# A change to a kernel

A Trainium2 kernel in raw Bass. Each change is traced through the code before it is run; then its result is given, and at the end why.

## The inputs

From the reference program:

~~~python
D_MODEL = 1024
BATCH = 1
SEQ = 256
DEPTH = 2
N_A_LAYERS = max(1, DEPTH // 2)
N_B_LAYERS = DEPTH - N_A_LAYERS
D_RNN = 1536
N_RNN_BLOCKS = 16
RNN_BLOCK = D_RNN // N_RNN_BLOCKS
CONV_WIDTH = 4
RGLRU_C = 8.0
D_FF = -(-8 * D_MODEL // (3 * 256)) * 256
N_HEADS = 16
N_KV_GROUPS = 4
HEADS_PER_GROUP = N_HEADS // N_KV_GROUPS
D_QK = 96
D_V = 64
ROPE_DIMS = D_QK // 4
ROPE_THETA = 500000.0
CMP_BLOCK = 32
CMP_STRIDE = 16
CMP_HIDDEN = 256
SEL_BLOCK = 64
SEL_TOPK = 8
WINDOW = 512
Q_BLOCK = 128
N_BRANCH = 3
EPS = 1e-6
N_MIXERS = 2
N_A = (DEPTH + 1) // N_MIXERS
N_B = DEPTH // N_MIXERS
S5_WIDTH = D_MODEL
S5_GROUP = 16
S5_GROUPS = S5_WIDTH // S5_GROUP
S5_STATE = 64
S5_CHUNK = 128
S5_DT_MIN = 1e-3
S5_DT_MAX = 1e-1
N_HEADS_2 = 8
HEAD_DIM = D_MODEL // N_HEADS_2
ATTN_WIDTH = N_HEADS_2 * HEAD_DIM
MOBA_BLOCK = 256
MOBA_TOPK = 3
ROT_DIM = HEAD_DIM // 4
D_FF_2 = 2816
MACARON_WEIGHT = 0.5
_drawn_inputs = setup_inputs
def setup_inputs(seed=0):
    out = dict(first_inputs(seed))
    for name, value in second_inputs(seed + 1).items():
        if name != "x":
            out[name + "_2"] = value
    return out
def setup_inputs(seed=0):
    import zlib
    import numpy as np
    out = dict(_drawn_inputs(seed))
    spreads = {}
    factors = {'norm_g': 3.683,
     'a_conv_b': 3.6,
     'a_b_ra': 8.0,
     'a_b_ix': 8.0,
     'kv_norm_g': 8.0,
     'cmp_pos_k': 8.0,
     'cmp_pos_v': 3.093,
     'b_gate_bias': 8.0,
     'ffn_norm_2': 3.506,
     'mix_norm_2': 5.904,
     's5_a_re_2': 8.0,
     's5_b_re_2': 2.892,
     's5_b_im_2': 2.913,
     's5_c_re_2': 2.963,
     's5_c_im_2': 2.906,
     'moba_q_norm_2': 8.0,
     'moba_k_norm_2': 8.0}
    for name, (base, spread) in spreads.items():
        noise = np.random.default_rng([zlib.crc32(name.encode()), seed]).standard_normal(out[name].shape)
        drawn = base * np.exp(spread * noise) if base else spread * noise
        out[name] = __import__('jax').numpy.asarray(drawn.astype(out[name].dtype))
    for name, factor in factors.items():
        out[name] = (out[name] * factor).astype(out[name].dtype)
    return out
~~~

## The kernel

This version passes the check below. Parts that the changes do not touch are left out, as marked.

~~~python
from contextlib import ExitStack
import numpy as np
import concourse.bass as bass
import concourse.mybir as mybir
ALU = mybir.AluOpType
ACT = mybir.ActivationFunctionType
AX = mybir.AxisListType
F32 = mybir.dt.float32
F32R = mybir.dt.float32r
I32 = mybir.dt.int32
P = 128
T = 256
D = 1024
KT = D // P
# ... lines 15 to 19 left out
GT = 3
# ... lines 21 to 42 left out
ST = 32
CH = 64
LC = T // CH
POW = LC + 1
# ... lines 47 to 60 left out
def layer_plan():
    return [
        dict(kind="rglru", gain="norm_00", scale=1.0),
        dict(kind="ffn", gain="norm_01", scale=1.0),
        dict(kind="nsa", gain="kv", scale=1.0),
        dict(kind="ffn", gain="norm_11", scale=1.0),
        dict(kind="final", gain=None, scale=1.0),
        dict(kind="ffn", gain="ffn_00", scale=0.5),
        dict(kind="s5", gain="mix_0", scale=1.0),
        dict(kind="ffn", gain="ffn_01", scale=0.5),
        dict(kind="ffn", gain="ffn_10", scale=0.5),
        dict(kind="moba", gain="mix_1", scale=1.0),
        dict(kind="ffn", gain="ffn_11", scale=0.5),
# ... lines 74 to 82 left out
def number_phases(phases):
    units, at = [], {k: 0 for k in HALF}
    hg = 0
    for n, ph in enumerate(phases):
        ph["u0"] = len(units)
        ph["norm"] = ph["hw"] = n
        ph["hg"] = hg if ph["gain"] else None
        hg += ph["gain"] is not None
        ph["next"] = phases[n + 1]["gain"] if n + 1 < len(phases) else None
        ph["next_hg"] = hg
# ... lines 93 to 97 left out
    ffns, after = [], False
    for ph in phases:
# ... lines 100 to 102 left out
        after = after or ph["kind"] == "nsa"
    ffns[0]["prep"] = ffns[1]["tables"] = True
    return units
def two_blocks(nc, ins, out, phases):
    units = number_phases(phases)
    n_halves = 2 * len(units)
    with ExitStack() as ctx:
        def sem(name):
            return ctx.enter_context(nc.semaphore(name))
# ... lines 112 to 132 left out
        hg_hi = sb("hg_hi", [P, KT, T], F32R)
        hg_lo = sb("hg_lo", [P, KT, T], F32R)
# ... lines 135 to 143 left out
        rstd = sb("rstd", [P, T])
# ... lines 145 to 160 left out
        bank = [nc.alloc_psum_tensor(f"bank{b}", [P, 512], F32) for b in range(8)]
# ... lines 162 to 186 left out
        for ph in phases:
# ... lines 188 to 333 left out
        for ph in phases:
# ... lines 335 to 339 left out
        class Attention:
# ... lines 341 to 352 left out
            def step(self, n):
# ... lines 354 to 359 left out
            def o_tile(self, group, b):
                tiles = slice(2 * group, 2 * group + 2) if self.nsa else slice(4 * group, 4 * group + 4)
                return tiles, slice(P * b, P * b + P)
# ... lines 363 to 368 left out
        for ph in phases:
# ... lines 370 to 374 left out
        s5_ident = s5_par[:, 3 * ST + CH:3 * ST + CH + P]
# ... lines 376 to 384 left out
        bp_s = [prep.sb(f"bp{i}", [P, 2, 4, LC, 32]) for i in range(2)]
# ... lines 386 to 394 left out
        u_s = s5.sb("u_s", [P, KT, T])
        over_u4 = s5.at
        u4_s = s5.sb("u4_s", [P, KT, 4, CH])
# ... lines 398 to 401 left out
        s5_late = Region(over_u4, after_ffn)
        glu = s5_late.sb("glu", [P, 2, KT, T], F32R)
        out_hi, out_lo = glu[:, 0], glu[:, 1]
        sig_s = s5_late.sb("sig_s", [P, 2, 2, T])
        s5_par_in = sem("s5_par_in")
        turn_made = sem("turn_made")
        lam_made = sem("lam_made")
        powers_made = sem("powers_made")
        pool_step = sem("pool_step")
        cb_in = [sem(f"cb_in{i}") for i in range(2)]
        cp_made = sem("cp_made")
        bp_made = sem("bp_made")
        prep_done = sem("prep_done")
        ba_kept = sem("ba_kept")
        k_made = sem("k_made")
        ba_spilled = [sem(f"ba_spilled{i}") for i in range(2)]
        ca_spilled = [sem(f"ca_spilled{i}") for i in range(2)]
        k_spilled = [sem(f"k_spilled{i}") for i in range(2)]
        turns_pool = sem("turns_pool")
        abs_made = sem("abs_made")
        table_made = sem("table_made")
        ba_in = [sem(f"ba_in{i}") for i in range(3)]
        ca_in = [sem(f"ca_in{i}") for i in range(4)]
# ... lines 425 to 435 stand in the diff
        gated = sem("gated")
        outhi_made = sem("outhi_made")
        outlo_made = sem("outlo_made")
        ba_dram = nc.dram_tensor("s5_ba", (KT, P, 2 * 4 * P), F32, kind="Internal").ap()
        ca_dram = nc.dram_tensor("s5_ca", (KT, P, 2 * 4 * P), F32, kind="Internal").ap()
        k_dram = nc.dram_tensor("s5_kernel", (KT * P, P), F32, kind="Internal").ap()
        def z_banks(r):
            return (bank[0], bank[1]) if r % 2 == 0 else (bank[2], bank[3])
        def y_bank(r):
            return bank[(7, 4)[r % 2]]
        def by_chunk(x):
            return x.rearrange("p k (c s) -> p k c s", s=LC)
        block = ctx.enter_context(nc.Block())
        @block.sync
        def _(sp):
            def load(unit, it=0, row_step=0):
                kind, row = units[unit]
                size = 2 * HALF[kind]
                if unit >= RAW:
                    sp.wait_ge(lo_made, 2 * (unit - RAW) + 2 + 2 * row_step * it)
                src = ins[kind]
                if row_step:
                    src = src[bass.ds(row + row_step * it, 1)].rearrange("a p n -> p (a n)")
                else:
                    src = src[row]
# ... lines 461 to 483 left out
        def _(pool):
# ... lines 485 to 593 left out
            def s5_weights(ph):
# ... lines 595 to 605 left out
                for kt in range(KT):
                    i = kt % 2
                    tiles = slice(4 * kt, 4 * kt + 4)
# ... lines 609 to 621 left out
                    shape = [P, 4, LC - 1, 32]
                    b_re, b_im = (bp_s[i][:, part, :, 0:1, :].broadcast_to(shape) for part in range(2))
                    w_re, w_im = (w[:, tiles, :, None].broadcast_to(shape) for w in (lp_re, lp_im))
                    out_re, out_im = bp_s[i][:, 0, :, 1:LC, :], bp_s[i][:, 1, :, 1:LC, :]
                    tmp = prep_tmp[:, :, 0:LC - 1, :]
# ... lines 627 to 635 left out
            def load_m(r):
                k_rows = k_dram.rearrange("(a c) n -> c a n", c=32)
                for row in range(LC):
                    pool.dma_start(m_slot[r % 2][32 * row:32 * row + 32, :, 32 * (LC - 1 - row):P],
                                   k_rows[:, 8 * r:8 * r + 8, 0:32 * (row + 1)]).then_inc(m_in[r % 2], 16)
# ... lines 641 to 703 left out
        def _(act):
            act.dma_start(vec[:, :], ins["vec"]).then_inc(consts_in, 16)
            act.dma_start(h[:, :, :], ins["x"]).then_inc(x_in, 16)
            def split_hi(half, it=0):
# ... lines 708 to 714 left out
                act.activation(w_hi[s][:, 0:n], raw[r][:, c * n:(c + 1) * n], ACT.Copy).then_inc(hi_made, 1)
            def make_hg_hi(gain_name, m):
                act.activation(hg_hi[:, m, :], h[:, m, :], ACT.Copy, scale=gain(gain_name, m)).then_inc(hghi_made, 1)
# ... lines 718 to 738 left out
            def ffn_phase(ph):
                half0 = 2 * ph["u0"]
                pairs0 = PAIRS * ph["f"]
                def pair(p, it=0):
# ... lines 743 to 752 left out
                    act.activation(hid_hi[:, bass.ds(p * 2 * T + 4 * T * it, 2 * T)] if p else hid_hi[:, 0:2 * T],
                                   hid_f[:, :], ACT.Copy).then_inc(hidhi_made, 1)
# ... lines 755 to 767 left out
            def keep_weights(kt):
# ... lines 769 to 775 left out
                for part in range(2):
                    act.activation(ba_sb[i][:, part, :, :], bank[5 + part][:, :].rearrange("p (q n) -> p q n", q=4), ACT.Copy)\
# ... lines 778 to 782 left out
            def rglru_phase(ph):
                half0 = 2 * ph["u0"]
                def gates(g):
# ... lines 786 to 799 left out
                    if g == 0:
                        act.activation(minus_sp8[:, :], sp4[:, :], ACT.Copy, scale=-2.0).then_inc(rexp_made, 1)
                        act.wait_ge(rexp_made, 1)
                    for q in range(GT):
                        act.activation(rec_s[:, GT * g + q, :], r[:, q, :], ACT.Exp,
                                       scale=minus_sp8[:, GT * g + q:GT * g + q + 1]).then_inc(rexp_made, 1)
                    act.wait_ge(rexp_made, GT * g + GT + 1)
                    for q in range(GT):
                        act.activation(r[:, q, :], r[:, q, :], ACT.Tanh,
                                       scale=sp4[:, GT * g + q:GT * g + q + 1]).then_inc(tanh_made, 1)
                    act.wait_ge(tanh_made, GT * g + GT)
                    act.activation(rt[:, :, :], r[:, :, :], ACT.Sqrt).then_inc(rroot_made, 1)
                def hi_of_rec(g):
# ... lines 813 to 815 left out
                    act.activation(rec_hi[:, GT * g:GT * g + GT, :], rec_f(g), ACT.Copy).then_inc(rechi_made, 1)
                for j in range(2 * RT):
# ... lines 818 to 820 left out
                    if j > RT and j % 2:
# ... lines 822 to 824 left out
                        act.activation(y, y, ACT.Gelu_apprx_tanh).then_inc(y_made, 1)
# ... lines 826 to 833 left out
            def attention(att, after_first=None):
                def exps(n):
                    job, branch, group, b, keys = att.step(n)
# ... lines 837 to 841 left out
                def keep(n):
                    job, branch, group, b, keys = att.step(n)
# ... lines 844 to 847 left out
                    for kt in range(b + 1):
                        act.activation(att.prob_t[n % 2][:, kt, :, :], bank[5 + kt][:, :].rearrange("p (i q) -> p i q", i=4),
                                       ACT.Copy).then_inc(prob_kept, 1)
                def hi_of_o(job):
# ... lines 852 to 855 left out
                    act.activation(att.o_hi[:, tiles, tokens], bank[(7, 4)[job % 2]][:, 0:width].rearrange("p (a q) -> p a q", q=P),
                                   ACT.Copy).then_inc(ohi_made, 1)
# ... lines 858 to 867 left out
            def nsa_phase(ph):
                half0 = 2 * ph["u0"]
                base = proj_n["nsa"]
                def hi_of_blocks(dst, src, made):
                    act.wait_ge(blk_made, made)
                    act.activation(dst[:, :, :], src[:, :, :], ACT.Copy).then_inc(blkhi_made, 1)
                for j in range(52):
# ... lines 875 to 878 left out
                    if 2 <= j < 10:
                        act.activation(hq_hi[:, j - 2, :], h[:, j - 2, :], ACT.Copy, scale=gain("norm_10", j - 2)).then_inc(hqhi_made, 1)
# ... lines 881 to 884 left out
                    if j == 33:
                        for side in range(2):
                            act.wait_ge(half_used, half0 + 26 + 8 * side)
                            act.activation(hid_t[:, side, :], bank[side][0:NG * NC, 0:T], ACT.Gelu_apprx_tanh).then_inc(cmp_gelu, 1)
                    if j == 44:
                        s5_lambda()
                    if j >= 34 and j < 50 and j % 2:
                        u = (j - 34) // 2
                        act.wait_ge(proj_read, base + 11 + u + 1)
                        act.activation(qr_s[0:96, 2 * u:2 * u + 2, :], q_s[0:96, 2 * u:2 * u + 2, :], ACT.Copy).then_inc(q_copied, 1)
# ... lines 895 to 898 left out
                def compressed_probs():
                    for b in range(2):
                        act.wait_ge(pc_turned, b + 1)
                        act.activation(prob_c[:, b, :, :], bank[5 + b][:, :].rearrange("p (g q) -> p g q", g=NG), ACT.Copy).then_inc(pc_kept, 1)
                attention(Attention("nsa"), compressed_probs)
                project(ph, half0 + 52, 1)
            def moba_phase(ph):
                half0 = 2 * ph["u0"]
                for j in range(24):
# ... lines 908 to 911 left out
                    if j < 16 and j % 2:
# ... lines 913 to 915 left out
                            act.wait_ge(qkms_made, u - 1)
                        act.activation(qk_sq[u % 2][:, :, :], qk_f[u % 2][:, :, :], ACT.Square).then_inc(qksq_made, 1)
                        act.activation(qk_s[:, 2 * u:2 * u + 2, :], qk_f[u % 2][:, :, :], ACT.Copy,
                                       scale=gain("q_gain" if u < 4 else "k_gain", 0)).then_inc(q_copied, 1)
                    if j == 17:
                        act.wait_ge(qkms_made, 8)
                        act.activation(qk_rms[:, :, :], bank[5][:, 0:32].rearrange("p (b n) -> p b n", b=2), ACT.Sqrt,
                                       bias=eps[:, :], scale=float(D // P)).then_inc(qkrms_made, 1)
                attention(Attention("moba"))
                project(ph, half0 + 24, 1)
            def s5_lambda():
                act.wait_ge(turn_made, 1)
                act.wait_ge(pool_const, 3)
                act.activation(s5_lim[:, :], s5_turn[:, :], ACT.Sin, scale=TWO_PI).then_inc(lam_made, 1)
                act.activation(s5_lre[:, :], s5_tmp[:, :], ACT.Sin, scale=-TWO_PI, bias=half_pi[:, :]).then_inc(lam_made, 1)
            def s5_table():
                act.wait_ge(turns_pool, 1)
                act.activation(cos_t[:, :, :], sin_t[:, :, :], ACT.Abs).then_inc(abs_made, 1)
                act.wait_ge(abs_made, 1)
                act.activation(sin_t[:, :, :], sin_t[:, :, :], ACT.Sin, scale=TWO_PI).then_inc(table_made, 1)
                act.activation(cos_t[:, :, :], cos_t[:, :, :], ACT.Sin, scale=-TWO_PI, bias=half_pi[:, :]).then_inc(table_made, 1)
                act.activation(decay[:, :, 1:CH], mag4[:, :, None].broadcast_to([P, ST, CH - 1]), ACT.Copy).then_inc(table_made, 1)
            def s5_phase(ph):
                half0 = 2 * ph["u0"]
# ... lines 940 to 969 stand in the diff
                for mp in range(4):
                    split(12 + mp, 13 + mp)
                    act.wait_ge(half_used, half0 + 13 + mp)
                    if mp >= 2:
                        act.wait_ge(gated, mp - 1)
                    for mm in range(2):
                        act.activation(sig_s[:, mp % 2, mm, :], bank[GLU_BANKS[2 * mp + mm]][:, 0:T], ACT.Sigmoid).then_inc(glu_sig, 1)
                    act.wait_ge(gated, mp + 1)
                    act.activation(out_hi[:, 2 * mp:2 * mp + 2, :], u_s[:, 2 * mp:2 * mp + 2, :], ACT.Copy).then_inc(outhi_made, 1)
                project(ph, half0 + 16, 1)
            act.wait_ge(x_in, 16)
            act.wait_ge(consts_in, 16)
            for m in range(KT):
                make_hg_hi(phases[0]["gain"], m)
                if m == 0:
                    split_hi(0)
            for half in range(1, SPLIT):
                split_hi(half)
            for ph in phases:
                if ph["kind"] == "ffn":
                    ffn_phase(ph)
                elif ph["kind"] == "final":
                    root(ph["norm"])
# ... lines 993 to 1004 left out
        def _(dve):
# ... lines 1006 to 1013 left out
            def make_hg_lo(gain_name, hg, m):
                dve.wait_ge(hghi_made, KT * hg + m + 1)
                dve.scalar_tensor_tensor(hg_lo[:, m, :], h[:, m, :], gain(gain_name, m),
                                         hg_hi[:, m, :].bitcast(F32), ALU.mult, ALU.subtract).then_inc(hg_made, 1)
            def invert(norm):
                dve.wait_ge(rms_made, norm + 1)
                dve.reciprocal(rstd[:, :], rms[:, :]).then_inc(rstd_made, 1)
                dve.wait_ge(rstd_made, norm + 1)
            halves_added = [0]
            def twice(row):
                return row[:, None, :].broadcast_to([P, 2, T])
            def two(x):
                return x.rearrange("p (a t) -> p a t", a=2)
            def add_to_h(ph, m, psum):
                dve.scalar_tensor_tensor(h[:, m, :], psum[:, T:2 * T], ph["scale"], h[:, m, :], ALU.mult, ALU.add).then_inc(h_half, 1)
                halves_added[0] += 1
                dve.wait_ge(h_half, halves_added[0])
                dve.scalar_tensor_tensor(h[:, m, :], psum[:, 0:T], ph["scale"], h[:, m, :], ALU.mult, ALU.add)\
# ... lines 1032 to 1050 left out
            def ffn_phase(ph):
                half0 = 2 * ph["u0"]
                pairs0 = PAIRS * ph["f"]
                def pair(p, it=0):
# ... lines 1055 to 1061 left out
                    dve.tensor_tensor(two(gate_s[:, :]), two(gate[:, :]), twice(rstd), ALU.mult).then_inc(gate_scaled, 1)
# ... lines 1063 to 1065 left out
                    dve.tensor_tensor(two(up_s[:, :]), two(up[:, :]), twice(rstd), ALU.mult).then_inc(up_scaled, 1)
# ... lines 1067 to 1071 left out
                    at = bass.ds(p * 2 * T + 4 * T * it, 2 * T) if p else slice(0, 2 * T)
# ... lines 1073 to 1126 left out
            def rglru_phase(ph):
# ... lines 1128 to 1166 left out
                for j in range(2 * RT):
# ... lines 1168 to 1170 left out
                    if j < RT and j % 2:
# ... lines 1172 to 1177 left out
                        dve.tensor_tensor(xb[:, m % (2 * GT):m % (2 * GT) + 2, 4:4 + T], two(bank[m // 2 % 4][:, :]), twice(rstd),
                                          ALU.mult).then_inc(xb_made, 1)
                    if j > RT and j % 2:
                        u = (j - RT) // 2
                        dve.wait_ge(half_used, half0 + j + 1)
                        dve.tensor_tensor(y_gelu[:, 2 * u:2 * u + 2, :], two(bank[j // 2 % 4][:, :]), twice(rstd), ALU.mult)\
# ... lines 1184 to 1206 left out
            def attention(att, after_first=None):
                def mask(n):
                    job, branch, group, b, keys = att.step(n)
# ... lines 1210 to 1231 left out
                def factor(n):
                    job, branch, group, b, keys = att.step(n)
# ... lines 1234 to 1264 left out
            def nsa_phase(ph):
                half0 = 2 * ph["u0"]
                base = proj_n["nsa"]
                def blocks(dst, src, rows, col, groups, pos):
                    windows = src[rows].rearrange("p g (n j) -> p g n j", j=CS)
                    n_rows = rows.stop - rows.start
                    for part in range(2):
                        dve.tensor_tensor(
                            dst[rows, CS * part:CS * part + CS, col:col + groups * NC].rearrange("p j (g n) -> p j g n", g=groups),
                            windows[:, :, part:part + NC, :].rearrange("p g n j -> p j g n"),
                            pos[rows, CS * part:CS * part + CS][:, :, None, None].broadcast_to([n_rows, CS, groups, NC]), ALU.add)\
# ... lines 1276 to 1282 left out
                for j in range(52):
# ... lines 1284 to 1291 left out
                    if j < 14 and j % 2:
                        u = j // 2
                        rows = P if u == 2 else 96
                        dve.wait_ge(half_used, half0 + j + 1)
                        dve.tensor_tensor(targets[u], two(bank[u % 4][0:rows, :]), rstd[0:rows, None, :].broadcast_to([rows, 2, T]),
# ... lines 1297 to 1304 left out
                    if j == 7:
                        dve.wait_ge(tabs_in, 32)
                        dve.wait_ge(proj_read, base + 3)
                        blocks(blk_k, kc_raw, slice(0, P), 0, NG, na_small[:, 0:CB])
                    if j == 11:
                        dve.wait_ge(blklo_made, 1)
                        own(dve.memset(blk_v[:, :, :], 0.0))
                        for e in range(2):
                            blocks(blk_v, vc_raw, slice(64 * e, 64 * e + 64), 2 * NC * e, 2, na_small[:, CB:2 * CB])
# ... lines 1314 to 1329 left out
                    if j == 38:
# ... lines 1331 to 1334 left out
                        for i in range(4):
                            rows = slice(32 * i, 32 * i + 32)
                            dve.tensor_copy(vc_s[rows, :, i, :], bank[6][rows, 0:NG * 64].rearrange("p (g v) -> p g v", g=NG))\
                               .then_inc(cmp_kept, 1)
                    if j >= 34 and j < 50 and j % 2:
                        u = (j - 34) // 2
                        dve.wait_ge(half_used, half0 + j + 1)
                        dve.scalar_tensor_tensor(q_s[0:96, 2 * u:2 * u + 2, :], two(bank[u % 4][0:96, :]), 96.0 ** -0.5,
                                                 rstd[0:96, None, :].broadcast_to([96, 2, T]), ALU.mult, ALU.mult).then_inc(proj_read, 1)
# ... lines 1344 to 1350 left out
                dve.tensor_tensor(gate_f[:, :], bank[4][0:48, 0:T], rstd[0:48, :], ALU.mult).then_inc(logits_scaled, 1)
# ... lines 1352 to 1377 left out
            def moba_phase(ph):
                half0 = 2 * ph["u0"]
                for j in range(24):
# ... lines 1381 to 1384 left out
                    if j < 16 and j % 2:
# ... lines 1386 to 1389 left out
                        dve.tensor_tensor(qk_f[u % 2][:, :, :], two(bank[u % 4][:, :]), twice(rstd), ALU.mult).then_inc(qkf_made, 1)
# ... lines 1391 to 1401 left out
                for u in range(4):
# ... lines 1403 to 1405 left out
                    dve.tensor_tensor(k, k, two(bank[u][:, :]), ALU.mult).then_inc(k_scaled, 1)
# ... lines 1407 to 1451 left out
                         dve.tensor_copy(pc_re[:, :, 0], s5_kre[:, :]),
                         dve.tensor_scalar(pc_in[:, :, 0], s5_kim[:, :], -1.0, None, ALU.mult),
                         dve.tensor_tensor(mag4[:, :], s5_mag[:, :], s5_mag[:, :], ALU.mult)])
                several([dve.tensor_tensor(mag4[:, :], mag4[:, :], mag4[:, :], ALU.mult)])
                for n in range(2):
                    several([dve.tensor_tensor(lp_re[:, :, n + 1], lp_re[:, :, n], re, ALU.mult),
                             dve.tensor_tensor(t0, lp_im[:, :, n], im, ALU.mult),
                             dve.tensor_tensor(lp_im[:, :, n + 1], lp_re[:, :, n], im, ALU.mult),
                             dve.tensor_tensor(t1, lp_im[:, :, n], re, ALU.mult)])
                    several([dve.tensor_tensor(lp_re[:, :, n + 1], lp_re[:, :, n + 1], t0, ALU.subtract),
                             dve.tensor_tensor(lp_im[:, :, n + 1], lp_im[:, :, n + 1], t1, ALU.add)])
                for n in range(POW - 1):
                    several([dve.tensor_tensor(pc_re[:, :, n + 1], pc_re[:, :, n], re, ALU.mult),
                             dve.tensor_tensor(t0, pc_in[:, :, n], im, ALU.mult),
                             dve.tensor_tensor(pc_in[:, :, n + 1], pc_in[:, :, n], re, ALU.mult),
                             dve.tensor_tensor(t1, pc_re[:, :, n], im, ALU.mult)])
                    several([dve.tensor_tensor(pc_re[:, :, n + 1], pc_re[:, :, n + 1], t0, ALU.add),
                             dve.tensor_tensor(pc_in[:, :, n + 1], pc_in[:, :, n + 1], t1, ALU.subtract)])
                dve.tensor_copy(t0, mag4[:, :]).then_inc(powers_made, 1)
            def s5_phase(ph):
                half0 = 2 * ph["u0"]
                def split(a, b):
                    for j in range(a, b):
# ... lines 1475 to 1489 stand in the diff
                    z_re, z_im = (b[:, :].rearrange("p (a c) -> p a c", a=8) for b in z_banks(r))
                    h_re, h_im = h_s[r % 2][:, 0], h_s[r % 2][:, 1]
                    def flat(x):
                        return x.rearrange("p a c -> p (a c)")
                    if r == 0:
                        dve.wait_ge(table_made, 3)
                    dve.wait_ge(ba_used, 2 * r + 2)
                    dve.tensor_tensor(t[0], z_re, cos, ALU.mult).then_inc(z_read, 1)
                    dve.tensor_tensor(t[1], z_im, sin, ALU.mult).then_inc(z_read, 1)
                    dve.tensor_tensor(t[2], z_re, sin, ALU.mult).then_inc(z_read, 1)
                    dve.tensor_tensor(t[3], z_im, cos, ALU.mult).then_inc(z_read, 1)
                    dve.wait_ge(z_read, 4 * r + 4)
                    several([dve.tensor_tensor(t[0], t[0], t[1], ALU.add),
# ... lines 1503 to 1508 stand in the diff
                    several([dve.tensor_tensor(t[0], t[0], sin, ALU.mult),
                             dve.tensor_tensor(t[3], t[3], cos, ALU.mult)])
                    if r >= 2:
                        dve.wait_ge(ca_used, 2 * r - 2)
                    dve.tensor_tensor(h_re, t[1], t[2], ALU.subtract).then_inc(h_made, 1)
                    dve.tensor_tensor(h_im, t[0], t[3], ALU.add).then_inc(h_made, 1)
                    dve.wait_ge(h_made, 2 * r + 2)
                def lo_of_g(r):
                    dve.wait_ge(ghi_made, r + 1)
                    dve.tensor_tensor(hg_lo[:, 2 * r:2 * r + 2, :], u_s[:, 2 * r:2 * r + 2, :], hg_hi[:, 2 * r:2 * r + 2, :].bitcast(F32),
                                      ALU.subtract).then_inc(glo_made, 1)
# ... lines 1520 to 1537 stand in the diff
                split(11, 12)
                for mp in range(4):
                    dve.wait_ge(glu_sig, 2 * mp + 2)
                    uu = u_s[:, 2 * mp:2 * mp + 2, :]
                    dve.tensor_tensor(uu, uu, sig_s[:, mp % 2, :, :], ALU.mult).then_inc(gated, 1)
                    split(12 + mp, 13 + mp)
                    dve.wait_ge(outhi_made, mp + 1)
                    dve.tensor_tensor(out_lo[:, 2 * mp:2 * mp + 2, :], uu, out_hi[:, 2 * mp:2 * mp + 2, :].bitcast(F32), ALU.subtract)\
                       .then_inc(outlo_made, 1)
                project(ph, half0 + 16, 1)
            dve.wait_ge(x_in, 16)
            dve.wait_ge(consts_in, 16)
            for m in range(KT):
                make_hg_lo(phases[0]["gain"], 0, m)
                if m == 0:
                    split_lo(0)
            for half in range(1, SPLIT):
                split_lo(half)
            if phase_of("rglru"):
                softplus_lambda()
            for ph in phases:
                if ph["kind"] == "ffn":
                    ffn_phase(ph)
                elif ph["kind"] == "final":
                    invert(ph["norm"])
                    for m in range(KT):
                        dve.scalar_tensor_tensor(h[:, m, :], h[:, m, :], gain("final", m), rstd[:, :],
# ... lines 1565 to 1578 left out
        def _(pe):
# ... lines 1580 to 1594 left out
            def from_hg(half, psum, it=0, hg=None, cols=P):
                hi, lo = weights(half, it)
                for k in range(KT):
                    if hg is not None:
                        pe.wait_ge(hg_made, KT * hg + k + 1)
                    last = three_passes(psum, hi[:, k * cols:(k + 1) * cols], lo[:, k * cols:(k + 1) * cols],
                                        hg_hi[:, k, :], hg_lo[:, k, :], k == 0, k == KT - 1)
                last.then_inc(half_used, 1)
# ... lines 1603 to 1616 left out
            def ffn_phase(ph):
                half0 = 2 * ph["u0"]
                pairs0 = PAIRS * ph["f"]
                def pair(p, it=0):
                    half = half0 + 4 * p
                    for side in range(2):
# ... lines 1623 to 1626 left out
                        for c in range(2):
                            from_hg(half + 2 * side + c, psum[:, c * T:(c + 1) * T], it,
                                    hg=ph["hg"] if p == 0 and side == 0 and c == 0 else None)
# ... lines 1630 to 1667 left out
            def chunk_weights(kt):
# ... lines 1669 to 1674 left out
                for part in range(2):
                    for q in range(4):
                        pe.transpose(bank[5 + part][:, P * q:P * q + P], b[:, part, q, :, :].rearrange("p s n -> p (s n)"), s5_ident)
                for part in range(2):
                    for q in range(4):
                        last = pe.matmul(bank[7][32 * q:32 * q + 32, 0:P], b[:, part, q, 0, :],
                                         c[:, part, q, 0:LC, :].rearrange("p s n -> p (s n)"), start=part == 0, stop=part == 1)
                last.then_inc(prep_done, 1)
            def rglru_phase(ph):
# ... lines 1684 to 1700 left out
                for j in range(2 * RT):
# ... lines 1702 to 1707 left out
                    from_hg(half0 + j, bank[u % 4][:, j % 2 * T:(j % 2 + 1) * T], hg=ph["hg"] if j == 0 else None)
# ... lines 1709 to 1723 left out
            def token_major(half, side, psum):
                hi, lo = weights(half)
                for b in range(2):
                    t = slice(P * b, P * b + P)
                    for q in range(KT // 2):
                        k = side * (KT // 2) + q
                        w = slice(q * T, (q + 1) * T)
                        out_ap = psum[b][:, 0:T]
                        pe.matmul(out_ap, hg_hi[:, k, t], hi[:, w], start=k == 0, stop=False)
                        pe.matmul(out_ap, hg_lo[:, k, t], hi[:, w], start=False, stop=False)
                        last = pe.matmul(out_ap, hg_hi[:, k, t], lo[:, w], start=False, stop=k == KT - 1)
                last.then_inc(half_used, 1)
            def attention(att, score, pv, step_waits, after_first):
                def scores(n):
                    job, branch, group, b, keys = att.step(n)
# ... lines 1739 to 1745 left out
                def turn(n):
                    job, branch, group, b, keys = att.step(n)
# ... lines 1748 to 1763 left out
                def kept_at(att, n):
                    return kept0[0] + sum(att.step(x)[3] + 1 for x in range(n))
# ... lines 1766 to 1779 left out
            def nsa_phase(ph):
                half0 = 2 * ph["u0"]
                base = proj_n["nsa"]
                for j in range(18):
# ... lines 1784 to 1786 left out
                    if j in (4, 5):
                        from_hg(half0 + j, bank[u % 4][:, j % 2 * T:(j % 2 + 1) * T])
                    elif j < 14:
                        from_hg(half0 + j, bank[u % 4][0:96, j % 2 * T:(j % 2 + 1) * T], hg=ph["hg"] if j == 0 else None, cols=96)
# ... lines 1791 to 1794 left out
                for j in range(18, 26):
# ... lines 1796 to 1799 left out
                    for q in range(4):
                        tok = 4 * (j - 18) + q
                        w = slice(T * q, T * q + T)
# ... lines 1803 to 1805 left out
                for j in range(26, 34):
# ... lines 1807 to 1809 left out
                    for q in range(4):
                        tok = 4 * (j - 26) + q
                        w = slice(T * q, T * q + T)
# ... lines 1813 to 1878 left out
                def step_waits(n):
                    group = att.step(n)[2]
# ... lines 1881 to 1891 left out
            def moba_phase(ph):
# ... lines 1893 to 1900 left out
                for j in range(16):
# ... lines 1902 to 1904 left out
                    from_hg(half0 + j, bank[u % 4][:, j % 2 * T:(j % 2 + 1) * T], hg=ph["hg"] if j == 0 else None)
# ... lines 1906 to 1917 left out
                        mean_of_heads(7)
                att = Attention("moba")
                pe.wait_ge(tabs_in, 16 * (2 * ("nsa" in sub_n) + 1))
                pe.wait_ge(qkrstd_made, 1)
                pe.wait_ge(proj_read, proj_n["moba"] + 8)
                for u in range(4):
                    for c in range(2):
                        for b in range(2):
                            r = qk_rstd[:, b, 8 + 2 * u + c:9 + 2 * u + c].broadcast_to([P, P])
                            last = pe.matmul(bank[u][:, T * c + P * b:T * c + P * b + P], r, att.ident, start=True, stop=True)
                    last.then_inc(krs_made, 1)
                def score(branch, hd, b):
                    return qk_s[:, hd, P * b:P * b + P], qk_s[:, 8 + hd, :]
                def pv(psum, group, b, i):
                    hd = 4 * group + i
                    job = 2 * group + b
                    for kt in range(b + 1):
                        last = pe.matmul(psum[:, P * i:P * i + P], v_s[:, kt, P * hd:P * hd + P], att.prob_t[job % 2][:, kt, i, :],
                                         start=kt == 0, stop=kt == b)
                    return last
                attention(att, score, pv, lambda n: pe.wait_ge(k_scaled, 4), None)
                project(ph, half0 + 24, 1, 8, mo_o,
                        lambda k: pe.wait_ge(o_made, job_n["moba"] + 2 * (k // 4) + 2))
# ... lines 1941 to 1947 stand in the diff
                        pe.wait_ge(ba_in[kt % 3], 16 * (kt // 3 + 1))
                        for q in range(4):
                            at = slice(CH * (4 * (kt % 2) + q), CH * (4 * (kt % 2) + q) + CH)
                            for part in range(2):
# ... lines 1952 to 1962 stand in the diff
                            a = 4 * (kt % 2) + q
                            pe.matmul(y_bank(r)[:, CH * a:CH * a + CH], m_slot[r % 2][:, a, :], u4_s[:, kt, q, :], start=True, stop=False)
                            for part in range(2):
                                last = pe.matmul(y_bank(r)[:, CH * a + 1:CH * a + CH], ca_slot[kt % 4][:, part, q, :],
                                                 h_s[r % 2][:, part, a, 0:CH - 1], start=False, stop=part == 1)
                        last.then_inc(ca_used, 1)
                def gate_products(i, columns):
                    side, mp = divmod(i, 4)
                    hi, lo = weights(half0 + 8 + i)
                    for mm in columns:
                        m = 2 * mp + mm
                        if side == 0 and mm == columns[0]:
# ... lines 1975 to 1981 stand in the diff
                                pe.wait_ge(glo_made, k // 2 + 1)
                            w = slice((2 * kk + mm) * P, (2 * kk + mm + 1) * P)
                            last = three_passes(bank[GLU_BANKS[m]][:, 0:T], hi[:, w], lo[:, w], hg_hi[:, k, :], hg_lo[:, k, :],
# ... lines 1985 to 2011 stand in the diff
                pe.wait_ge(glu_sig, 8)
                project(ph, half0 + 16, 1, 8, glu,
                        lambda k: pe.wait_ge(outlo_made, k // 2 + 1))
            for ph in phases:
                if ph["kind"] == "ffn":
                    ffn_phase(ph)
                elif ph["kind"] == "final":
                    mean_square(ph["norm"])
                elif ph["kind"] == "rglru":
                    rglru_phase(ph)
                elif ph["kind"] == "nsa":
                    nsa_phase(ph)
                elif ph["kind"] == "moba":
                    moba_phase(ph)
                elif ph["kind"] == "s5":
                    s5_phase(ph)
def units_8(w):
    n = w.shape[1]
    return w.reshape(KT, P, n // 256, 2, P).transpose(2, 1, 3, 0, 4).reshape(n // 256, P, 2 * KT * P)
def units_k(w):
    kt = w.shape[0] // P
    return w.reshape(kt, P, D // P, P).transpose(2, 1, 0, 3).reshape(D // P, P, kt * P)
def units_cols(w, cols):
# ... lines 2035 to 2056 left out
def rotary_table(rows, half):
# ... lines 2058 to 2060 left out
    out = np.zeros((rows, 2 * T), np.float32)
# ... lines 2062 to 2075 left out
def rows_padded(a, rows=P):
    return np.concatenate([a, np.zeros((rows - a.shape[0],) + a.shape[1:], a.dtype)])
# ... lines 2078 to 2083 left out
def lay_out(i):
    gk, gv = NG * 96, NG * 64
    kv = i["kv_w"]
    k_cmp, v_cmp, k_sel, v_sel, k_win, v_win = np.split(kv, np.cumsum([gk, gv, gk, gv, gk]), axis=1)
# ... lines 2088 to 2137 left out
    starts = LC * np.arange(CH, dtype=np.float32)
# ... lines 2139 to 2158 left out
~~~

## The check

Each version is built for the chip and then run in the instruction-level simulator with its race detector on. The run must end, and the outputs must be finite and agree with the reference within bounds. A version can fail by a data race, a semaphore race, a deadlock, NaN or inf, wrong values, a read of memory that it has not written, or a refusal by the build. The simulator fills memory that was never written with NaN and refuses most reads of bytes that still belong to an earlier tile.

## Change 1, to the kernel above

~~~diff
--- before.py
+++ after.py
@@ -425,11 +425,15 @@
         m_in = [sem(f"m_in{i}") for i in range(2)]
         ba_used = sem("ba_used")
         ca_used = sem("ca_used")
+        u_made = sem("u_made")
         u4_made = sem("u4_made")
         z_read = sem("z_read")
         z_scanned = sem("z_scanned")
         h_made = sem("h_made")
+        u4_turned = sem("u4_turned")
         g_made = sem("g_made")
+        g_turned = sem("g_turned")
+        g_kept = sem("g_kept")
         ghi_made = sem("ghi_made")
         glo_made = sem("glo_made")
         glu_sig = sem("glu_sig")
@@ -940,30 +944,41 @@
                 def split(a, b):
                     for j in range(a, b):
                         split_hi(half0 + j + SPLIT)
+                def keep_chunk_rows(r):
+                    act.wait_ge(u4_turned, r + 1)
+                    act.activation(u4_s[:, 2 * r:2 * r + 2, :, :], y_bank(r)[:, :].rearrange("p (k q c) -> p k q c", k=2, q=4), ACT.Copy)\
+                       .then_inc(u4_made, 1)
                 def gelu(r):
                     act.wait_ge(ca_used, 2 * r + 2)
-                    y = y_bank(r)[:, :].rearrange("p (k q c) -> p k q c", k=2, q=4)
-                    for q in range(4):
-                        for step in range(LC):
-                            act.activation(by_chunk(u_s[32 * q:32 * q + 32, 2 * r:2 * r + 2, :])[:, :, :, step],
-                                           y[32 * step:32 * step + 32, :, q, :], ACT.Gelu_apprx_tanh).then_inc(g_made, 1)
+                    act.activation(u4_s[:, 2 * r:2 * r + 2, :, :], y_bank(r)[:, :].rearrange("p (k q c) -> p k q c", k=2, q=4),
+                                   ACT.Gelu_apprx_tanh).then_inc(g_made, 1)
                 def hi_of_g(r):
                     if r == 0:
                         act.wait_ge(half_used, half0 + 8)
-                    act.wait_ge(g_made, 16 * (r + 1))
-                    act.activation(hg_hi[:, 2 * r:2 * r + 2, :], u_s[:, 2 * r:2 * r + 2, :], ACT.Copy).then_inc(ghi_made, 1)
+                    act.wait_ge(g_turned, r + 1)
+                    g = two(y_bank(r)[:, :])
+                    act.activation(hg_hi[:, 2 * r:2 * r + 2, :], g, ACT.Copy).then_inc(ghi_made, 1)
+                    act.activation(u_s[:, 2 * r:2 * r + 2, :], g, ACT.Copy).then_inc(g_kept, 1)
+                def two(x):
+                    return x.rearrange("p (a t) -> p a t", a=2)
                 split(0, 2)
                 root(ph["norm"])
-                split(2, 4)
-                split(4, 6)
-                split(6, 8)
+                split(2, 3)
+                keep_chunk_rows(0)
+                split(3, 5)
+                keep_chunk_rows(1)
+                split(5, 7)
+                keep_chunk_rows(2)
+                split(7, 8)
                 gelu(0)
+                keep_chunk_rows(3)
                 hi_of_g(0)
                 gelu(1)
                 hi_of_g(1)
                 gelu(2)
+                split(8, 9)
                 hi_of_g(2)
-                split(8, 11)
+                split(9, 11)
                 gelu(3)
                 hi_of_g(3)
                 split(11, 12)
@@ -1475,15 +1490,8 @@
                         split_lo(half0 + j + SPLIT)
                 def keep_u(r):
                     dve.wait_ge(half_used, half0 + 2 * r + 2)
-                    u = by_chunk(two(bank[5 + r % 2][:, :]))
-                    scale = by_chunk(twice(rstd))
-                    for q in range(4):
-                        rows = slice(32 * q, 32 * q + 32)
-                        for step in range(LC):
-                            row = LC - 1 - step
-                            dve.tensor_tensor(u4_s[32 * row:32 * row + 32, 2 * r:2 * r + 2, q, :], u[rows, :, :, step],
-                                              scale[rows, :, :, step], ALU.mult).then_inc(u4_made, 1)
-                def states(r):
+                    dve.tensor_tensor(u_s[:, 2 * r:2 * r + 2, :], two(bank[5 + r % 2][:, :]), twice(rstd), ALU.mult).then_inc(u_made, 1)
+                def states(r, between=None):
                     tiles = slice(8 * r, 8 * r + 8)
                     cos, sin, keep = cos_t[:, tiles, :], sin_t[:, tiles, :], decay[:, tiles, :]
                     t = [x[:, :, :] for x in rot]
@@ -1503,6 +1511,8 @@
                              dve.tensor_tensor(t[3], t[3], t[2], ALU.subtract)])
                     dve.tensor_tensor_scan(flat(t[0]), flat(keep), flat(t[0]), 0.0, ALU.mult, ALU.add).then_inc(z_scanned, 1)
                     dve.tensor_tensor_scan(flat(t[3]), flat(keep), flat(t[3]), 0.0, ALU.mult, ALU.add).then_inc(z_scanned, 1)
+                    if between:
+                        between()
                     dve.wait_ge(z_scanned, 2 * r + 2)
                     several([dve.tensor_tensor(t[1], t[0], cos, ALU.mult),
                              dve.tensor_tensor(t[2], t[3], sin, ALU.mult)])
@@ -1515,23 +1525,22 @@
                     dve.wait_ge(h_made, 2 * r + 2)
                 def lo_of_g(r):
                     dve.wait_ge(ghi_made, r + 1)
-                    dve.tensor_tensor(hg_lo[:, 2 * r:2 * r + 2, :], u_s[:, 2 * r:2 * r + 2, :], hg_hi[:, 2 * r:2 * r + 2, :].bitcast(F32),
+                    dve.tensor_tensor(hg_lo[:, 2 * r:2 * r + 2, :], two(y_bank(r)[:, :]), hg_hi[:, 2 * r:2 * r + 2, :].bitcast(F32),
                                       ALU.subtract).then_inc(glo_made, 1)
                 split(0, 2)
                 invert(ph["norm"])
                 keep_u(0)
-                split(2, 4)
+                split(2, 3)
                 keep_u(1)
+                split(3, 4)
                 states(0)
-                split(4, 6)
                 keep_u(2)
                 states(1)
-                split(6, 8)
                 keep_u(3)
                 states(2)
                 lo_of_g(0)
-                lo_of_g(1)
-                states(3)
+                split(4, 8)
+                states(3, lambda: lo_of_g(1))
                 lo_of_g(2)
                 split(8, 11)
                 lo_of_g(3)
@@ -1941,7 +1950,7 @@
             def s5_phase(ph):
                 half0 = 2 * ph["u0"]
                 def chunk_inputs(r):
-                    pe.wait_ge(u4_made, 16 * (r + 1))
+                    pe.wait_ge(u4_made, r + 1)
                     if r >= 2:
                         pe.wait_ge(z_read, 4 * (r - 1))
                     for kt in (2 * r, 2 * r + 1):
@@ -1952,11 +1961,35 @@
                                 last = pe.matmul(z_banks(r)[part][:, at], ba_slot[kt % 3][:, part, q, :], u4_s[:, kt, q, :],
                                                  start=True, stop=True)
                         last.then_inc(ba_used, 1)
+                def rows_of(q):
+                    return s5_ident[:, 32 * q:32 * q + 32]
+                def turn_inputs(r):
+                    pe.wait_ge(u_made, r + 1)
+                    if r >= 2:
+                        pe.wait_ge(u4_made, r - 1)
+                    out = y_bank(r)[:, :].rearrange("p (k q c) -> p k q c", k=2, q=4)
+                    for q in range(4):
+                        for step in range(LC):
+                            row = LC - 1 - step
+                            last = pe.matmul(out[32 * row:32 * row + 32, :, q, :], rows_of(q),
+                                             by_chunk(u_s[:, 2 * r:2 * r + 2, :])[:, :, :, step], start=True, stop=True)
+                    last.then_inc(u4_turned, 1)
+                def turn_outputs(r):
+                    pe.wait_ge(g_made, r + 1)
+                    out = y_bank(r)[:, :].rearrange("p (k c s) -> p k c s", k=2, s=LC)
+                    for step in range(LC):
+                        for q in range(4):
+                            last = pe.matmul(out[32 * q:32 * q + 32, :, :, step], rows_of(step), u4_s[:, 2 * r:2 * r + 2, q, :],
+                                             start=True, stop=True)
+                    last.then_inc(g_turned, 1)
                 def chunk_outputs(r):
                     pe.wait_ge(m_in[r % 2], 16 * LC * (r // 2 + 1))
                     pe.wait_ge(h_made, 2 * r + 2)
                     if r >= 2:
-                        pe.wait_ge(g_made, 16 * (r - 1))
+                        pe.wait_ge(g_kept, r - 1)
+                        pe.wait_ge(glo_made, r - 1)
+                    else:
+                        pe.wait_ge(u4_made, r + 3)
                     for kt in (2 * r, 2 * r + 1):
                         pe.wait_ge(ca_in[kt % 4], 16 * (kt // 4 + 1))
                         for q in range(4):
@@ -1975,7 +2008,8 @@
                             if mp < 3:
                                 pe.wait_ge(z_read, 12 if mp == 0 else 16)
                             else:
-                                pe.wait_ge(g_made, 48 if m == 6 else 64)
+                                pe.wait_ge(g_kept, 3 if m == 6 else 4)
+                                pe.wait_ge(glo_made, 3 if m == 6 else 4)
                         for kk in range(4):
                             k = 4 * side + kk
                             if mp == 0 and mm == 0 and kk % 2 == 0:
@@ -1985,27 +2019,39 @@
                                                 k == 0, k == KT - 1)
                     if columns[-1] == 1:
                         last.then_inc(half_used, 1)
-                def u_unit(u):
-                    for c in range(2):
-                        if c == 0 and u >= 2:
-                            pe.wait_ge(u4_made, 16 * (u - 1))
-                        from_hg(half0 + 2 * u + c, bank[5 + u % 2][:, c * T:(c + 1) * T], hg=ph["hg"] if u == 0 and c == 0 else None)
-                u_unit(0)
+                def u_half(u, c):
+                    if c == 0 and u >= 2:
+                        pe.wait_ge(u_made, u - 1)
+                    from_hg(half0 + 2 * u + c, bank[5 + u % 2][:, c * T:(c + 1) * T], hg=ph["hg"] if u == 0 and c == 0 else None)
+                u_half(0, 0)
+                u_half(0, 1)
                 mean_square(ph["norm"])
-                u_unit(1)
+                u_half(1, 0)
+                turn_inputs(0)
+                u_half(1, 1)
                 chunk_inputs(0)
-                u_unit(2)
+                u_half(2, 0)
+                turn_inputs(1)
+                u_half(2, 1)
                 chunk_inputs(1)
-                u_unit(3)
+                u_half(3, 0)
+                turn_inputs(2)
+                u_half(3, 1)
                 chunk_outputs(0)
                 chunk_inputs(2)
+                turn_inputs(3)
+                turn_outputs(0)
                 chunk_outputs(1)
                 chunk_inputs(3)
+                turn_outputs(1)
                 chunk_outputs(2)
-                for i in range(3):
-                    gate_products(i, (0, 1))
+                gate_products(0, (0, 1))
+                turn_outputs(2)
+                gate_products(1, (0, 1))
+                gate_products(2, (0, 1))
                 gate_products(3, (0,))
                 chunk_outputs(3)
+                turn_outputs(3)
                 gate_products(3, (1,))
                 for i in range(4, 8):
                     gate_products(i, (0, 1))
~~~

### Trace

1. The hunks, in order.
- Semaphores `u_made`, `u4_turned`, `g_turned`, `g_kept` are added.
- ACT: `keep_chunk_rows` copies `y_bank(r)` to `u4_s`; `gelu` writes `u4_s` in one instruction; `hi_of_g` reads `y_bank(r)` into `hg_hi` and `u_s`; the order changes.
- DVE: `keep_u` writes `u_s` from bank 5/6; `states` gains `between`.
- DVE: `between()` runs after the scans.
- DVE: `lo_of_g` reads `y_bank(r)`; the splits move.
- PE: `chunk_inputs` waits `u4_made >= r+1`.
- PE: `turn_inputs` and `turn_outputs` are new matmuls into `y_bank(r)`; `chunk_outputs` has new waits.
- PE: `gate_products` waits on `g_kept` and `glo_made`.
- PE: `u_half` replaces `u_unit`; the order changes.

2. Banks. `y_bank` is 7 for r = 0, 2 and 4 for r = 1, 3. The u banks are 5, 6, 5, 6. Each y bank now holds, in turn, turned inputs, chunk outputs and turned outputs.

3. The readers of the turned output. After `turn_outputs(r)` increments `g_turned`, ACT issues two reads of the whole bank:
- `act.activation(hg_hi[...], g, ACT.Copy).then_inc(ghi_made, 1)`
- `act.activation(u_s[...], g, ACT.Copy).then_inc(g_kept, 1)`

DVE's `lo_of_g(r)` waits only `dve.wait_ge(ghi_made, r + 1)` and then reads `two(y_bank(r)[:, :])`, all 128 partitions by 512 columns. Is that read ordered against the second activation? `ghi_made` rises on the first activation, just as the second starts on the same bank. No printed DVE line waits on `g_kept`; only PE does.

4. Could an indirect chain close it?
- r = 0, bank 7. `lo_of_g(0)` follows `states(2)`, which waits `ba_used >= 6` and `ca_used >= 2`. On PE, `chunk_inputs(2)` and `chunk_outputs(0)` come before `turn_outputs(0)`, so these waits carry nothing about `hi_of_g(0)`. The last DVE split before it is `split(3, 4)`, whose ACT partner lies in `split(3, 5)`, earlier than `gelu(0)`. The pair is open.
- r = 1, bank 4. `lo_of_g(1)` runs inside `states(3)`, after `ba_used >= 8`. That comes from `chunk_inputs(3)`, which precedes `turn_outputs(1)`. Open as well.
- r = 2. `states(3)` waits `ca_used >= 4`, from `chunk_outputs(1)`. Nothing ties it to `g_kept >= 3`.
- r = 3. DVE `split(8, 11)` pairs with ACT `split(8, 9)` and `split(9, 11)`, issued before `hi_of_g(3)`. Open again.

The Trainium skill, in "PSUM — Partial Sum Buffer", states that two engines on one bank and quadrant at once raise a collision error, a ScalarE read against a VectorE read included. In the passing version `lo_of_g` read `u_s` in SBUF, so this pair is new and unordered on all four trips.

5. Is the rest free of deadlock? The `split_hi`, `split_lo` and `weights` waits are left out, so only the printed waits are followed.
- `turn_inputs(0)` needs `u_made >= 1`. `keep_u(0)` needs `half_used >= half0+2`, given by `u_half(0,1)`, and `invert`, fed by `mean_square` earlier on PE.
- `chunk_inputs(0)` needs `u4_made >= 1`, from `keep_chunk_rows(0)` after `u4_turned >= 1`.
- `turn_inputs(1)` needs `keep_u(1)`, which needs `half0+4` from `u_half(1,1)`.
- `turn_inputs(2)` needs `keep_u(2)`, after `states(0)`, which needs `ba_used >= 2`. Given.
- `chunk_outputs(0)` needs `u4_made >= 3`, from `keep_chunk_rows(2)`, which precedes `gelu(0)` on ACT.
- `turn_inputs(3)` needs `keep_u(3)` after `states(1)`, and `u4_made >= 2`.
- `chunk_outputs(1)` needs `u4_made >= 4`; `keep_chunk_rows(3)` follows `gelu(0)`, whose `ca_used >= 2` is already given.
- `chunk_outputs(2)` needs `g_kept >= 1` and `glo_made >= 1`; `lo_of_g(0)` follows `states(2)`, whose inputs are given.
- `chunk_outputs(3)` needs `h_made >= 8` and `glo_made >= 2`. `lo_of_g(1)` needs `turn_outputs(1)`, earlier on PE.

Among the moved items, DVE `split(4, 8)` now comes after `lo_of_g(0)`, and ACT `split(5, 7)` before `keep_chunk_rows(2)`. These make halves `half0+j+SPLIT`. With `SPLIT` at 4 or more they are halves `half0+8` onward, first used by `gate_products(0)`, which follows. The value of `SPLIT` is left out. The printed waits form no cycle.

6. PE writes against PSUM readers.
- `turn_inputs(2)` rewrites bank 7 after `u4_made >= 1`, the read by `keep_chunk_rows(0)`; `turn_inputs(3)` likewise with 2.
- `turn_inputs(0)` writes bank 7 after `u_made >= 1`, which follows `invert` and so `root`, whichever bank that reads.
- `chunk_outputs(0)` and `(1)` wait 3 and 4 on `u4_made`, covering the last copies out of banks 7 and 4.
- `turn_outputs(r)` waits `g_made >= r+1`, the gelu read of that bank.
- `chunk_outputs(2)` waits for both readers of trip 0.
- `u_half(2,0)` waits `u_made >= 1` before reusing bank 5.

Each of these has its line.

7. SBUF hazards.
- `gelu(r)` overwrites `u4_s[:, 2r:2r+2]` after `ca_used >= 2r+2`. The Trainium skill, in "TensorE: Matmul & The Clock Gate", states that matmuls complete in program order, so the reads in `chunk_inputs(r)` are finished too.
- The `u_s` write in `hi_of_g(r)` follows `g_turned`, hence the reads in `turn_inputs(r)`.
- The gating `dve.tensor_tensor(uu, uu, sig_s...)` waits `glu_sig`, which the sigmoids raise later on ACT than the `g_kept` copies. For mp = 3 PE's `g_kept >= 4` also stands in the chain if m = 7 takes that branch; part of it is left out.
- `glu` overlays `u4_s`; `out_hi` is written after `gated`, downstream of `hi_of_g(3)` and `turn_outputs(3)`.

None of these is the first fault.

8. Values and operands. `rows_of(q)` is [128, 32], so `lhsT.T @ rhs` picks partitions 32q to 32q+31. In `turn_inputs` they land at partitions `32*row` with `row = 3 - step`, column block q, as the old `keep_u` placed them. `turn_outputs` takes rows `32*step`, block q, to partitions 32q at token `4c + step`, as the old `gelu` did. Each matmul has N = 128, float32, output starting at 0, 32, 64 or 96, a form that `chunk_weights` also uses on `bank[7]`. Every one has `start=True, stop=True`, which clears bits and not data, so the sixteen outputs coexist. All use the full 128 rows, so no row tiles differ. New is the two-dimensional stepped output `out[..., :, :, step]`; the Trainium skill does not say that it is refused. `lo_of_g` has one PSUM input, which is legal.

9. Counts. `u_made`, `u4_turned`, `u4_made`, `g_made`, `g_turned`, `g_kept` each reach 4 from one engine in order, and the largest waits are 4. No semaphore race appears.

10. Weighing. The build is expected to pass, with some risk from the stepped matmul output and the four new semaphores, and the unseen split waits leave some risk of a hang. The fault present on every schedule is the unordered pair of steps 3 and 4: ACT's `g_kept` copy and DVE's `lo_of_g(0)` both read bank 7 with no wait between them. The forecast is a PSUM bank conflict reported at r = 0. A pass would need the detector to ignore two reads.

Verdict before the run: it fails with a data race (chance of passing: 22 in 100).

### Result

The version failed with a data race.

~~~text
PsumBankConflict: PSUM bank conflict (core 0): DVE READ(bank7) and the earlier Activation READ(bank7) both use PSUM bank 7, partitions 0-31, and nothing orders them: the earlier instruction is Activation instruction #652 and engine DVE is only synchronized with Activation instructions through #651.
Prior Instruction I-3423 : ACT Activation out=[dt.float32@u_s_182_set:[[2048, 128], [1, 512]]] in=[dt.float32@bank7_set:[[512, 128], [1, 512]], 0, 1, 0] func=ActivationFunctionType.Copy  update:S[g_kept]++1
Current Instruction I-6238 : DVE TensorTensor wait:S[ghi_made]>=1 out=[dt.float32r@hg_lo_51_set:[[2048, 128], [1, 512]]] in=[dt.float32@bank7_set:[[512, 128], [1, 512]], dt.float32@hg_hi_50_set:[[2048, 128], [1, 512]]] op=AluOpType.subtract  update:S[glo_made]++1
  Fi
~~~

## Trying a fix

Steps 3 and 4 found this: on bank 7, Activation #652 is the `g_kept` copy, while `lo_of_g(0)` waits `ghi_made`, reaching only #651. DVE must wait for `g_kept` at `r + 1`; placed inside `lo_of_g`, one line mends all four trips.

~~~diff
--- before.py
+++ after.py
@@ -1526,4 +1526,5 @@
                 def lo_of_g(r):
                     dve.wait_ge(ghi_made, r + 1)
+                    dve.wait_ge(g_kept, r + 1)
                     dve.tensor_tensor(hg_lo[:, 2 * r:2 * r + 2, :], two(y_bank(r)[:, :]), hg_hi[:, 2 * r:2 * r + 2, :].bitcast(F32),
                                       ALU.subtract).then_inc(glo_made, 1)
~~~

`g_kept` rises once per trip on ACT, so `r + 1` covers the second read of either y bank. ACT issues that copy directly after the `ghi_made` one and needs nothing from `lo_of_g(r)` first, so no cycle arises. The main risk is a hidden fault: the lifetime of `s5_ident`, a left-out split wait, or the values of the stepped matmul outputs. A pass is likelier than not. Chance of passing: 77 in 100.

The patched version passed the check.

The run confirms that the added wait is enough in the simulator; the patched version was not run on a chip. The patch cures the fault: `lo_of_g(r)` starts after both ACT reads of the bank. The change stays whole, and only the overlap of `lo_of_g` with the second copy is given up. Swapping the two copies in `hi_of_g` should also serve (not run), as `ghi_made` would then rise last.

## Why change 1 failed

The rule comes from the Trainium skill, "PSUM — Partial Sum Buffer": two engines may not access one bank and 32-partition quadrant at once, read against read included. Before the change, `lo_of_g` read `u_s` in SBUF and never touched the bank.

A chip would be harmed whenever the two reads overlap in time (not run): by that page, overlapping ScalarE and VectorE reads raise `PSUM_COLLISION`, status 1004, and mostly return wrong data.

The trace in hindsight. Step 3 decided it, by pairing the `g_kept` copy with `lo_of_g`'s wait on `ghi_made` alone; step 4 placed it at r = 0, as the message reports. One remark in step 7 is false: the branch of `gate_products` is not partly left out but printed whole between the listing and the diff, and `gate_products(3, (1,))` has side 0, mp = 3, `mm == columns[0]` and m = 7, so it does wait `g_kept >= 4`.

Step 5 rested on the left-out `split_hi`, `split_lo` and `weights` waits and on the unprinted `SPLIT`, and step 4 paired the splits without seeing those waits.

The first result settles that the build accepts the stepped matmul output and the four new semaphores, and that the detector reports two reads of one bank. The patched version keeps the same order of splits, the same turning matmuls and the same PE waits, so its pass closes in the simulator the doubt about a hang and the question of step 8's values. No second fault showed.

To carry over. When a change makes two of TensorE, ScalarE and VectorE access one PSUM bank and quadrant, check that each access is ordered, directly or through other waits, after the other engine's last access that comes before it, not only after an earlier one; two reads collide too.
